# A change to a kernel

A Trainium2 kernel in raw Bass. Each change is traced through the code before it is run; then its result is given, and at the end why.

## The inputs

From the reference program:

~~~python
D_MODEL = 1024
BATCH = 1
SEQ = 512
DEPTH = 1
DEC_BATCH = 8
DEC_SEQ = 4
PAST_LEN = 256
PAGE_SIZE = 128
HEAD_DIM = 64
N_HEADS = 12
ATTN_WIDTH = N_HEADS * HEAD_DIM
CONV_CH = D_MODEL - ATTN_WIDTH
CONV_GROUPS = CONV_CH // HEAD_DIM
CONV_WIDTH = 31
IN_COLS = 3 * ATTN_WIDTH + 2 * CONV_CH
DILATIONS = ((128, 1), (512, 4), (2048, 16))
MAX_WINDOW = 2048
BAND_BLOCK = 128
ROPE_THETA = 10000.0
ATTN_SCALE = HEAD_DIM ** -0.5
NEG_INF = -1e30
N_KEYS = 128
N_EXPERTS = N_KEYS * N_KEYS
PEER_HEADS = 8
PEER_TOPK = 16
D_QUERY = 256
HALF_Q = D_QUERY // 2
PEER_CHUNK = 256
RMS_EPS = 1e-6
LN_EPS = 1e-5
kernel_name = 'hymba_conformer_dilated_peer_step'
_drawn_inputs = setup_inputs
def setup_inputs(seed: int = 0) -> dict:
    key = jax.random.key(seed)
    ks = jax.random.split(key, 20)
    w_buf = min(MAX_WINDOW, PAST_LEN)
    def nrm(k, shape, s):
        return s * jax.random.normal(k, shape, jnp.float32)
    return {
        'x_prompt': nrm(ks[0], (BATCH, SEQ, D_MODEL), 1.0),
        'x_sample': nrm(ks[1], (DEC_BATCH, DEC_SEQ, D_MODEL), 1.0),
        'cache_k': nrm(ks[2], (DEPTH, DEC_BATCH, w_buf, N_HEADS, HEAD_DIM), 1.0),
        'cache_v': nrm(ks[3], (DEPTH, DEC_BATCH, w_buf, N_HEADS, HEAD_DIM), 1.0),
        'state_conv': nrm(ks[4], (DEPTH, DEC_BATCH, CONV_WIDTH - 1, CONV_CH), 0.5),
        'norm1_g': 1.0 + nrm(ks[5], (DEPTH, D_MODEL), 0.01),
        'w_in': nrm(ks[6], (DEPTH, D_MODEL, IN_COLS), D_MODEL ** -0.5),
        'conv_w': nrm(ks[7], (DEPTH, CONV_WIDTH, CONV_CH), CONV_WIDTH ** -0.5),
        'conv_b': nrm(ks[8], (DEPTH, CONV_CH), 0.01),
        'conv_ln_g': 1.0 + nrm(ks[9], (DEPTH, CONV_CH), 0.01),
        'conv_ln_b': nrm(ks[10], (DEPTH, CONV_CH), 0.01),
        'w_out': nrm(ks[11], (DEPTH, D_MODEL, D_MODEL), D_MODEL ** -0.5),
        'norm2_g': 1.0 + nrm(ks[12], (DEPTH, D_MODEL), 0.01),
        'w_query': nrm(ks[13], (DEPTH, D_MODEL, PEER_HEADS * D_QUERY), D_MODEL ** -0.5),
        'sub_keys1': nrm(ks[14], (DEPTH, N_KEYS, HALF_Q), HALF_Q ** -0.5),
        'sub_keys2': nrm(ks[15], (DEPTH, N_KEYS, HALF_Q), HALF_Q ** -0.5),
        'expert_u': nrm(ks[16], (DEPTH, N_EXPERTS, D_MODEL), D_MODEL ** -0.5),
        'expert_v': nrm(ks[17], (DEPTH, N_EXPERTS, D_MODEL), 0.5),
        'final_g': 1.0 + nrm(ks[18], (D_MODEL,), 0.01),
    }
def setup_inputs(seed=0):
    import zlib
    import numpy as np
    out = dict(_drawn_inputs(seed))
    spreads = {}
    factors = {'norm1_g': 3.192,
     'conv_ln_g': 71.48,
     'conv_ln_b': 69.843,
     'final_g': 190.852,
     'conv_b': 4.051,
     'norm2_g': 22.762}
    for name, (base, spread) in spreads.items():
        noise = np.random.default_rng([zlib.crc32(name.encode()), seed]).standard_normal(out[name].shape)
        drawn = base * np.exp(spread * noise) if base else spread * noise
        out[name] = __import__('jax').numpy.asarray(drawn.astype(out[name].dtype))
    for name, factor in factors.items():
        out[name] = (out[name] * factor).astype(out[name].dtype)
    return out
~~~

## The kernel

This version passes the check below. Parts that the changes do not touch are left out, as marked.

~~~python
from contextlib import ExitStack
import numpy as np
# ... lines 3 to 8 stand in the diff
ACT = mybir.ActivationFunctionType
AX_X = mybir.AxisListType.X
P = 128
D = 1024
KT = D // P
SEQ = 512
DEC_B, DEC_T = 8, 4
NS = DEC_B * DEC_T
T = SEQ + NS
HT = T // 2
# ... lines 19 to 23 left out
CH = D - AW
# ... lines 25 to 31 left out
SCALE = HD ** -0.5
RMS_EPS, LN_EPS = 1e-6, 1e-5
DILATIONS = ((128, 1), (512, 4), (2048, 16))
PH, TOPK, NK = 8, 16, 128
SLOTS = PH * TOPK
CPP = 16
PARTS = NK // CPP
CG = 4
GROUPS = CPP // CG
# ... lines 41 to 63 stand in the diff
    out, at, led, done = [], 0, 0, 0
    def lead(upto):
        nonlocal led
        while led < min(upto, count):
            if n + led in starts:
                out.append(("s", starts[n + led]))
            out.append(("h", n + led))
            led += 1
# ... lines 72 to 83 stand in the diff
def build_steps():
    out = []
    for gg in range(GROUPS):
        out += [x for x in group_steps(gg, True, False) if x[0] in "shb"]
    return out
def rope_tables():
    half = HD // 2
    inv = np.power(np.float32(10000.0), -np.arange(half, dtype=np.float32) * np.float32(2.0 / HD))
    pos = np.zeros((TILES, P), np.float32)
    pos[:4] = np.arange(SEQ, dtype=np.float32).reshape(4, P)
# ... lines 94 to 99 left out
def reach_count(dist):
    n = np.zeros(dist.shape, np.float64)
# ... lines 102 to 106 left out
def prompt_mask():
    t = np.arange(SEQ)
    m = added_mask(reach_count(t[:, None] - t[None, :]))
    return np.ascontiguousarray(m.reshape(4, P, SEQ).transpose(1, 0, 2))
# ... lines 111 to 123 left out
def project(nc, d, s):
    with ExitStack() as ctx:
        sb = lambda n, sh, dt=F32: ctx.enter_context(nc.sbuf_tensor(n, sh, dt))
        sem = lambda n: ctx.enter_context(nc.semaphore(n))
# ... lines 128 to 154 left out
        kept_stored, k_stored, v_stored, g_stored = (sem(x + "_stored") for x in ("kept", "k", "v", "g"))
        hist_zero = sem("hist_zero")
        ss_set = sem("ss_set")
        block = ctx.enter_context(nc.Block())
# ... lines 159 to 161 left out
        def _(sp):
            sp.dma_start(g1[:], d.g1).then_inc(tab_in, 16)
            sp.dma_start(xT[:, :, cols(0)], d.xT[:, :, cols(0)]).then_inc(x0_in, 16)
            for n in range(NCB):
                sp.dma_start(w[:, n], d.w_in[n]).then_inc(w_loaded[n], 16)
                if n == 1:
                    sp.dma_start(xT[:, :, P:T], d.xT[:, :, P:T]).then_inc(x_in, 16)
            sp.dma_start(gs[:, :, :, 0:TAPS - 1], d.state).then_inc(hist_in, 16)
            sp.dma_start(d.out_cs[:, 0:TAPS - 1 - DEC_T], d.state_rows[:, DEC_T:TAPS - 1]).then_inc(kept_stored, 16)
            for i in range(TILES):
                r = ROWS[i]
                sp.wait_ge(roped, i + 1)
                sp.dma_start(d.out_k[i * P:i * P + r], qkr[0:r, AW:]).then_inc(k_stored, 16)
                sp.wait_ge(evacuated, NCB * i + 9)
                sp.dma_start(d.out_v[i * P:i * P + r], v[0:r, i]).then_inc(v_stored, 16)
                if i >= 3:
                    sp.wait_ge(g_ready, i + 1)
                    if i == 3:
                        sp.dma_start(d.out_cp, g[P - (TAPS - 1):P]).then_inc(g_stored, 16)
                    else:
                        sp.dma_start(d.out_cs[:, TAPS - 1 - DEC_T:], g[0:NS]).then_inc(g_stored, 16)
            sp.wait_ge(kept_stored, 16)
            sp.wait_ge(k_stored, 16 * TILES)
            sp.wait_ge(v_stored, 16 * TILES)
            sp.wait_ge(g_stored, 32)
            sp.wait_ge(hist_in, 16)
        @block.scalar
        def _(act):
# ... lines 190 to 229 left out
        def _(dve):
# ... lines 231 to 234 left out
            def scale_x(a, b):
                nc.vector.tensor_tensor(xT[:, :, a:b], xT[:, :, a:b],
                                        spread(g1[:].rearrange("p (k o) -> p k o", o=1), [P, KT, b - a]),
                                        ALU.mult).then_inc(xg_ready, 1)
            scale_x(0, P)
            dve.wait_ge(squared, TILES)
            nc.vector.tensor_scalar(ss[:], ss[:], 1.0 / D, RMS_EPS, ALU.mult, ALU.add).then_inc(meaned, 1)
# ... lines 242 to 245 left out
            def rope(i):
# ... lines 247 to 253 left out
                for half in range(2):
                    sn = sin[0:r, i, half * 32:half * 32 + 32].rearrange("p (o e) -> p o e", o=1)
                    nc.vector.tensor_tensor(o4[:, :, half], x4[:, :, 1 - half], spread(sn, [r, n, HD // 2]),
                                            ALU.mult).then_inc(rot_ready, 1)
# ... lines 258 to 261 left out
                nc.vector.tensor_tensor(qkr[0:r].rearrange("p (h e) -> p h e", e=HD),
                                        qk[0:r].rearrange("p (h e) -> p h e", e=HD),
                                        spread(cs, [r, n, HD]), ALU.mult).then_inc(cos_ready, 1)
# ... lines 265 to 270 left out
                nc.vector.tensor_tensor(g[0:r], u1[0:r], sg[0:r], ALU.mult).then_inc(g_ready, 1)
# ... lines 272 to 291 left out
        def _(pe):
# ... lines 293 to 322 left out
def mix(nc, d, s):
# ... lines 324 to 331 left out
    with ExitStack() as ctx:
        sb = lambda n, sh, dt=F32: ctx.enter_context(nc.sbuf_tensor(n, sh, dt))
        sem = lambda n: ctx.enter_context(nc.semaphore(n))
# ... lines 335 to 371 left out
        gained, biased, sig_ready, gated = sem("gained"), sem("biased"), sem("sig_ready"), sem("gated")
        g_turned, g_taken = sem("g_turned"), sem("g_taken")
        block = ctx.enter_context(nc.Block())
        ident, qT, kT, v, gp, gs, catT = s.ident, s.qT, s.kT, s.v, s.gp, s.gs, s.catT
        @block.sync
        def _(sp):
            sp.dma_start(pmask[:], d.pmask).then_inc(mask_in, 16)
            sp.dma_start(smask[:], d.smask).then_inc(mask_in, 16)
            sp.dma_start(cw[:], d.conv_w).then_inc(conv_in, 16)
            sp.dma_start(cb[:], d.conv_b).then_inc(conv_in, 16)
            sp.dma_start(lng[:], spread(d.ln_g, [P, CH])).then_inc(ln_in, 16)
            sp.dma_start(lnb[:], spread(d.ln_b, [P, CH])).then_inc(ln_in, 16)
            for b in range(DEC_B):
                if b >= RING:
                    sp.wait_ge(summed, UP + b - RING + 1)
                sp.dma_start(ckT[:, b % RING], d.ckT[b]).then_inc(cache_in[b % RING], 16)
                sp.dma_start(cv[:, b % RING], d.cv[b]).then_inc(cache_in[b % RING], 16)
        @block.gpsimd
        def _(pool):
            nc.gpsimd.memset(qbd[:], 0.0).then_inc(qbd_zero, 1)
            pool.wait_ge(qbd_zero, 1)
            for j in range(PAIRS):
                for hh in range(2):
                    a, r0 = 64 * hh, 8 * j + 4 * hh
                    nc.gpsimd.tensor_copy(qbd[a:a + 64, :, j, r0:r0 + DEC_T],
                                          qT[a:a + 64, j, SEQ:T].rearrange("p (b t) -> p b t", t=DEC_T)
                                          ).then_inc(qbd_ready, 1)
        @block.tensor
        def _(pe):
# ... lines 401 to 432 left out
            def weigh(u):
# ... lines 434 to 469 left out
            for i in range(TILES):
                for c in range(2):
                    at = (i % 2) * CH + c * P
                    ins = pe.transpose(s_ps[i // 2][0:ROWS[i], at:at + P], y[:, c, cols(i)], ident[:])
                ins.then_inc(y_turned, 1)
            for i in range(TILES):
                r = ROWS[i]
                pe.wait_ge(gated, i + 1)
# ... lines 478 to 486 left out
        def _(act):
            def exp(u):
                r, n = rows(u), keys(u)
                act.wait_ge(neg_ready, u + 1)
                if u >= 3:
                    act.wait_ge(turned, u - 2)
                nc.scalar.activation(pr[0:r, u % 3, 0:n], sm[0:r, u % 3, 0:n], ACT.Exp, bias=nmx[0:r, u:u + 1],
                                     scale=SCALE, accum_out=den[0:r, u:u + 1]).then_inc(exped, 1)
            def copy(u):
                act.wait_ge(turned, u + 1)
                if u >= 3:
                    act.wait_ge(summed, u - 2)
                if u < UP:
                    n = keys(u)
                    nc.scalar.copy(prT[:, u % 3, 0:n], t_ps[u % 2][:, 0:n]).then_inc(copied, 1)
                else:
                    nc.scalar.copy(prT[:, u % 3, 0:2 * SROWS], t_ps[u % 2][:, 0:2 * SROWS])
                    nc.scalar.copy(prT[0:NS, u % 3, 2 * SROWS:3 * SROWS],
                                   t_ps[u % 2][0:NS, 2 * SROWS:3 * SROWS]).then_inc(copied, 1)
            for t in range(U + 2):
                if t < U:
                    exp(t)
                if t >= 2:
                    copy(t - 2)
            act.wait_ge(eps_added, 1)
            nc.scalar.activation(lr[:], lr[:], ACT.Sqrt).then_inc(rooted, 1)
            for i in range(TILES):
                act.wait_ge(biased, i + 1)
                nc.scalar.activation(ysig[0:ROWS[i], i], yn[0:ROWS[i], i], ACT.Sigmoid).then_inc(sig_ready, 1)
        @block.vector
        def _(dve):
            def row_max(u):
# ... lines 519 to 530 left out
                nc.vector.tensor_scalar(nmx[0:r, u:u + 1], mx[0:r, u:u + 1], -SCALE, None,
                                        ALU.mult).then_inc(neg_ready, 1)
            def inverse(u):
# ... lines 534 to 536 left out
                if u >= UP:
                    dve.wait_ge(rden_ready, u + 1)
                    nc.vector.tensor_scalar(pr[0:r, u % 3, 0:n], pr[0:r, u % 3, 0:n], rden[0:r, u:u + 1], None,
                                            ALU.mult).then_inc(scaled, 1)
            def norm(u):
                i, h = units[u]
                dve.wait_ge(summed, u + 1)
                if u < UP:
# ... lines 545 to 547 left out
                    nc.vector.tensor_scalar(attn[:, i % 2, h * HD:(h + 1) * HD], o_ps[u % 2][:, 0:HD],
                                            rden[:, u:u + 1], None, ALU.mult).then_inc(normed, 1)
# ... lines 550 to 603 left out
            for i in range(TILES):
                r = ROWS[i]
                nc.vector.tensor_scalar(yn[0:r, i], s_ps[i // 2][0:r, (i % 2) * CH:(i % 2 + 1) * CH],
                                        mv[0:r, i, 0:1], lr[0:r, i:i + 1], ALU.subtract, ALU.mult
                                        ).then_inc(centred, 1)
            dve.wait_ge(ln_in, 32)
            for i in range(TILES):
                r = ROWS[i]
                dve.wait_ge(centred, i + 1)
                nc.vector.tensor_tensor(yn[0:r, i], yn[0:r, i], lng[0:r], ALU.mult).then_inc(gained, 1)
            for i in range(TILES):
                r = ROWS[i]
                dve.wait_ge(gained, i + 1)
                nc.vector.tensor_tensor(yn[0:r, i], yn[0:r, i], lnb[0:r], ALU.add).then_inc(biased, 1)
            for i in range(TILES):
                r = ROWS[i]
                dve.wait_ge(sig_ready, i + 1)
                nc.vector.tensor_tensor(yn[0:r, i], yn[0:r, i], ysig[0:r, i], ALU.mult).then_inc(gated, 1)
            for i in range(TILES):
                r = ROWS[i]
# ... lines 624 to 629 stand in the diff
def choose(nc, d, s):
    with ExitStack() as ctx:
        sb = lambda n, sh, dt=F32: ctx.enter_context(nc.sbuf_tensor(n, sh, dt))
        sem = lambda n: ctx.enter_context(nc.semaphore(n))
        wo = sb("wo", [P, KT, D])
        x1 = sb("x1", [P, TILES, D])
        xr = sb("xr", [P, 2, D])
        g2 = sb("g2", [P, KT])
        ss = sb("ss2", [P, TILES])
        rt = sb("rt2", [P, TILES])
        wq = sb("wq", [P, 4, KT, P])
        keysT = sb("keysT", [P, 2, NK])
        qh = sb("qh", [P, 4, T])
        sc = sb("sc", [P, 2, TILES, 2, NK])
# ... lines 644 to 656 left out
        wf = sb("wf", [P, T])
        rest = sb("rest", [P, T])
        banks = [ctx.enter_context(nc.psum_tensor(f"bank{b}", [P, 512], F32)) for b in range(8)]
# ... lines 660 to 672 left out
        block = ctx.enter_context(nc.Block())
        ident, catT, h2T, e1T, e2T, w3 = s.ident, s.catT, s.h2T, s.e1T, s.e2T, s.w3
# ... lines 675 to 677 left out
        def _(sp):
            sp.dma_start(wo[:], d.w_out).then_inc(wo_in, 16)
            sp.dma_start(x1[:, 0:4], d.x[0:SEQ].rearrange("(i p) n -> p i n", p=P)).then_inc(x_in, 16)
            sp.dma_start(x1[0:NS, 4], d.x[SEQ:T]).then_inc(x_in, 16)
            sp.dma_start(g2[:], d.g2).then_inc(g2_in, 16)
            sp.dma_start(keysT[:], d.keysT).then_inc(keys_in, 16)
            sp.dma_start(iota[:], d.iota[:, 0:TOPK]).then_inc(iota_in, 16)
            def load(it):
                for b in range(4):
                    wait(sp, q_done, 4 * it + b - 3)
                    src = d.w_q[bass.ds(4 * it + b, 1)].rearrange("o p k n -> (o p) k n")
                    sp.dma_start(wq[:, b], src).then_inc(wq_in[b], 16)
            load(0)
            with sp.Fori(1, PH // 2) as it:
                load(it)
            sp.wait_ge(added, 2 * TILES)
            sp.dma_start(d.x1[0:SEQ].rearrange("(i p) n -> p i n", p=P), x1[:, 0:4]).then_inc(x1_stored, 16)
            sp.dma_start(d.x1[SEQ:T], x1[0:NS, 4]).then_inc(x1_stored, 16)
            sp.wait_ge(x1_stored, 32)
        @block.tensor
        def _(pe):
            def out_projection(i):
                for n in range(2):
                    b = 2 * (i % 2) + n
                    wait(pe, added, 2 * i + n - 3)
# ... lines 703 to 706 left out
            def turn(i):
                r = ROWS[i]
                pe.wait_ge(scaled, i + 1)
                for n in range(2):
                    b = 4 + 2 * (i % 2) + n
                    wait(pe, h_taken, 2 * i + n - 3)
# ... lines 713 to 725 left out
            def head(it, hh):
                for half in range(2):
                    b = 2 * hh + half
                    pe.wait_ge(wq_in[b], 16 * (it + 1))
                    for z in range(2):
                        q = 4 * it + b
                        wait(pe, q_taken, 2 * q + z - 3)
# ... lines 733 to 740 left out
                for i in range(TILES):
                    u = 5 * (2 * it + hh) + i
                    wait(pe, s_taken, u - 3)
# ... lines 744 to 763 left out
        def _(act):
# ... lines 765 to 775 left out
            def head(it, hh):
                for half in range(2):
                    b = 2 * hh + half
                    for z in range(2):
# ... lines 780 to 783 left out
                        nc.scalar.copy(qh[:, b, z * HT:(z + 1) * HT], banks[2 * half + z][:, 0:HT]).then_inc(q_taken, 1)
                for i in range(TILES):
# ... lines 786 to 789 left out
                    nc.scalar.copy(sc[0:r, hh, i].rearrange("p a n -> p (a n)"),
                                   banks[4 + (5 * hh + i) % 4][0:r, 0:2 * NK]).then_inc(s_taken, 1)
# ... lines 792 to 800 left out
        def _(pool):
# ... lines 802 to 837 left out
        def _(dve):
# ... lines 839 to 841 left out
            def take(i):
                r = ROWS[i]
                for n in range(2):
                    dve.wait_ge(x_turned, 2 * i + n + 1)
                    g = g2[:, 4 * n:4 * n + 4].rearrange("p (k o) -> p k o", o=1)
                    nc.vector.tensor_tensor(h2T[:, 4 * n:4 * n + 4, cols(i)],
                                            banks[4 + 2 * (i % 2) + n][:, 0:4 * r].rearrange("p (k t) -> p k t", t=r),
                                            spread(g, [P, 4, r]), ALU.mult).then_inc(h_taken, 1)
# ... lines 850 to 887 left out
            def search_sums(it, hh, i):
# ... lines 889 to 891 left out
                x, val, at = cand[0:r, hh, i], top[0:r, hh, i], ci[0:r, hh, i]
# ... lines 893 to 895 left out
                nc.vector.max_index(at[:, 0:8], val[:, 0:8], x).then_inc(top_step, 1)
# ... lines 897 to 901 left out
                nc.vector.max_index(at[:, 8:16], val[:, 8:16], x).then_inc(top_step, 1)
            def split(it, hh):
# ... lines 904 to 915 left out
                for lo, hi, r in ((0, 4, P), (4, 5, NS)):
                    dst = tops[0:r, lo:hi, bass.ds(n, 1)].rearrange("p i o k -> p i (o k)")
                    nc.vector.tensor_copy(dst, top[0:r, hh, lo:hi]).then_inc(tops_kept, 1)
            def hits(it, hh):
                n = 2 * it + hh
                for half in range(2):
                    dve.wait_ge(split_ready, 2 * (n + 1))
                    wait(dve, decoded, 2 * (2 * n + half - 1))
# ... lines 924 to 930 left out
            def decode(it, hh):
                n = 2 * it + hh
                for half in range(2):
                    for g, (lo, hi, r) in enumerate(((0, 4, P), (4, 5, NS))):
                        dve.wait_ge(picked, 4 * n + 2 * half + g + 1)
                        dst = ef[0:r, half, lo:hi, bass.ds(n, 1)].rearrange("p i o k -> p i (o k)")
                        nc.vector.tensor_reduce(dst, hit[0:r, half, lo:hi], AX_X, ALU.add).then_inc(decoded, 1)
# ... lines 938 to 963 left out
            for n, (lo, hi, r) in enumerate(parts):
                dve.wait_ge(sub_ready, n + 1)
                nc.vector.tensor_copy(tops[0:r, lo:hi], shift[0:r, lo:hi]).then_inc(shifted, 1)
            dve.wait_ge(gate_exp, 1)
            for lo, hi, r in parts:
                nc.vector.tensor_reduce(gsum[0:r, lo:hi], tops[0:r, lo:hi], AX_X, ALU.add).then_inc(gate_sum, 1)
            for n, (lo, hi, r) in enumerate(parts):
                dve.wait_ge(gate_sum, n + 1)
                nc.vector.reciprocal(gsum[0:r, lo:hi], gsum[0:r, lo:hi]).then_inc(gate_inv, 1)
            for n, (lo, hi, r) in enumerate(parts):
                dve.wait_ge(gate_inv, n + 1)
                for i in range(lo, hi):
                    inv = gsum[0:r, i].rearrange("p (h o) -> p h o", o=1)
                    ins = nc.vector.tensor_tensor(tops[0:r, i], tops[0:r, i], spread(inv, [r, PH, TOPK]), ALU.mult)
                ins.then_inc(gates, 1)
            dve.wait_ge(slot_turned, 1)
            for n, dst in enumerate((e1T, e2T, wf)):
                nc.vector.tensor_copy(dst[:, 0:SEQ], banks[n][:])
                nc.vector.tensor_copy(dst[:, SEQ:T], banks[3][:, n * NS:(n + 1) * NS]).then_inc(slot_taken, 1)
            dve.wait_ge(slot_taken, 3)
            nc.vector.tensor_copy(w3[:, 0], wf[:]).then_inc(w_step, 1)
            dve.wait_ge(w_step, 1)
            nc.vector.tensor_tensor(rest[:], wf[:], w3[:, 0], ALU.subtract).then_inc(w_step, 1)
            dve.wait_ge(w_step, 2)
            nc.vector.tensor_copy(w3[:, 1], rest[:]).then_inc(w_step, 1)
            dve.wait_ge(w_step, 3)
            nc.vector.tensor_tensor(w3[:, 2], rest[:], w3[:, 1], ALU.subtract).then_inc(w_step, 1)
def experts(nc, d, s):
# ... lines 992 to 1000 stand in the diff
        wsec = sb("wsec", [P, 2, 3, CPP, UT_MAX], BF16)
        iota_f = sb("iota_f", [P, NK])
        count_k = sb("count_k", [P, NK, TB], BF16)
        count_c = sb("count_c", [P, CPP, UT_MAX], BF16)
        a_ps = [ctx.enter_context(nc.psum_tensor(f"a_ps{b}", [P, 512], F32)) for b in range(4)]
        y_ps = [ctx.enter_context(nc.psum_tensor(f"y_ps{b}", [P, 512], F32)) for b in range(2)]
        g_ps = [ctx.enter_context(nc.psum_tensor(f"g_ps{b}", [P, 512], F32)) for b in range(2)]
        u_in = [sem(f"u_in{b}") for b in range(2)]
        v_in = [sem(f"v_in{b}") for b in range(2)]
        iota_in, consts = sem("iota_in"), sem("consts")
        a_done, acted, gated = sem("a_done"), sem("acted"), sem("gated")
        v_done, y_added = sem("v_done"), sem("y_added")
# ... lines 1013 to 1024 stand in the diff
            with eng.Fori(1, PARTS - 1) as part:
                for gg in range(GROUPS):
                    group(part, gg, True)
# ... lines 1028 to 1070 stand in the diff
                if unit_at[w] == n:
                    pe.wait_ge(w_ready, UPP * part + w + 1)
                pe.wait_ge(hot_ready, m + 1)
                wait(pe, built, m - 1)
                for t in range(TB):
                    out = g_ps[n % 2][:, t * 3 * CPP:(t + 1) * 3 * CPP].rearrange("p (w c) -> p w c", w=3)
                    ins = pe.matmul(out, hot[:, n % HOTS, :, t], wsec[:, w % 2, :, :, (n - unit_at[w]) * TB + t],
                                    start=True, stop=True)
                ins.then_inc(g_done, 1)
# ... lines 1080 to 1085 stand in the diff
                        activate(part, gg, *at)
                    if what == "v":
                        weigh(*before(part, gg), *at)
                    if what == "b":
                        gates(part + 1, *at)
            run_parts(pe, group)
            for m in range(KT):
                for z in range(2):
# ... lines 1094 to 1108 stand in the diff
            nc.vector.memset(yT[:], 0.0)
            iota = iota_f[:].rearrange("p (k o) -> p k o", o=1)
            nc.vector.tensor_copy(count_c[:], spread(iota[:, 0:CPP], [P, CPP, UT_MAX]))
            nc.vector.tensor_copy(count_k[:], spread(iota, [P, NK, TB])).then_inc(consts, 1)
            def one_hots(part, n):
                wait(dve, g_done, BPP * part + n - (HOTS - 1))
                dve.wait_ge(consts, 1)
                key = e1T[:, n * TB:(n + 1) * TB].rearrange("p (o t) -> p o t", o=1)
                nc.vector.tensor_tensor(hot[:, n % HOTS], count_k[:], spread(key, [P, NK, TB]), ALU.is_equal
                                        ).then_inc(hot_ready, 1)
            def second(part, w):
# ... lines 1120 to 1122 left out
                key = e2T[:, t0:t0 + n].rearrange("p (o t) -> p o t", o=1)
                if w == 0:
                    wait(dve, moved, part)
                wait(dve, w_ready, uw)
                dve.wait_ge(consts, 1)
                nc.vector.tensor_tensor(eq2[:, :, 0:n], count_c[:, :, 0:n], spread(key, [P, CPP, n]), ALU.is_equal
                                        ).then_inc(eq_ready, 1)
                wait(dve, g_done, BPP * part + (unit_at[w - 1] if w else unit_at[UPP - 1] - BPP))
                dve.wait_ge(eq_ready, uw + 1)
                for i in range(3):
                    wi = w3[:, i, t0:t0 + n].rearrange("p (o t) -> p o t", o=1)
                    ins = nc.vector.tensor_tensor(wsec[:, w % 2, i, :, 0:n], eq2[:, :, 0:n], spread(wi, [P, CPP, n]),
                                                  ALU.mult)
                ins.then_inc(w_ready, 1)
                if w == UPP - 1:
                    nc.vector.tensor_scalar(e2T[:], e2T[:], -float(CPP), None, ALU.add).then_inc(moved, 1)
            def take_gates(part, n):
                dve.wait_ge(g_done, BPP * part + n + 1)
                if n == 0:
                    wait(dve, v_done, 2 * KT * GROUPS * (part - 1))
                dve.wait_ge(consts, 1)
                src = g_ps[n % 2][:, 0:TB * 3 * CPP].rearrange("p (t w c) -> p t c w", t=TB, w=3)
                dst = gate[:, bass.ds(part % 2, 1), :, n * TB:(n + 1) * TB].rearrange("p o c t -> p t (o c)")
                nc.vector.tensor_reduce(dst, src, AX_X, ALU.add).then_inc(built, 1)
            def multiply(part, gg, c, z):
                q = 2 * (CG * (GROUPS * part + gg) + c) + z
# ... lines 1149 to 1156 stand in the diff
                dve.wait_ge(v_done, q + 1)
                acc = yT[:, m, z * HT:(z + 1) * HT]
                nc.vector.tensor_tensor(acc, acc, y_ps[z][:, 0:HT], ALU.add).then_inc(y_added, 1)
            def build(part, what, n):
                {"s": second, "h": one_hots, "b": take_gates}[what](part, n)
            for what, n in build_steps():
                build(0, what, n)
            def group(part, gg, do_build):
                for what, *at in steps(part, gg, do_build):
                    if what == "a":
# ... lines 1167 to 1173 stand in the diff
                for z in range(2):
                    add(PARTS - 1, GROUPS - 1, m, z)
def finish(nc, d, s):
    with ExitStack() as ctx:
        sb = lambda n, sh, dt=F32: ctx.enter_context(nc.sbuf_tensor(n, sh, dt))
        sem = lambda n: ctx.enter_context(nc.semaphore(n))
        x1 = sb("x1_back", [P, TILES, D])
        xo = sb("xo", [P, TILES, D])
        gf = sb("gf", [P, D])
        ss = sb("ss3", [P, TILES])
        rt = sb("rt3", [P, TILES])
        banks = [ctx.enter_context(nc.psum_tensor(f"f_ps{b}", [P, 512], F32)) for b in range(4)]
# ... lines 1186 to 1188 left out
        block = ctx.enter_context(nc.Block())
        ident, yT = s.ident, s.yT
        @block.sync
        def _(sp):
            sp.dma_start(x1[:, 0:4], d.x1[0:SEQ].rearrange("(i p) n -> p i n", p=P)).then_inc(x_in, 16)
            sp.dma_start(x1[0:NS, 4], d.x1[SEQ:T]).then_inc(x_in, 16)
            sp.dma_start(gf[:], spread(d.gf, [P, D])).then_inc(g_in, 16)
            for i in range(TILES):
                sp.wait_ge(done, i + 1)
                sp.dma_start(d.out_y[i * P:i * P + ROWS[i]], xo[0:ROWS[i], i]).then_inc(stored, 16)
            sp.wait_ge(stored, 16 * TILES)
        @block.tensor
        def _(pe):
            for i in range(TILES):
                for n in range(2):
                    q = 2 * i + n
                    wait(pe, added, q - 3)
                    for j in range(4):
                        ins = pe.transpose(banks[q % 4][0:ROWS[i], j * P:(j + 1) * P], yT[:, 4 * n + j, cols(i)],
                                           ident[:])
                    ins.then_inc(turned, 1)
        @block.scalar
        def _(act):
            for i in range(TILES):
                r = ROWS[i]
                act.wait_ge(added, 2 * (i + 1))
                nc.scalar.activation(xo[0:r, i], x1[0:r, i], ACT.Square, accum_out=ss[0:r, i:i + 1]
                                     ).then_inc(squared, 1)
                act.wait_ge(meaned, i + 1)
                nc.scalar.activation(rt[0:r, i:i + 1], ss[0:r, i:i + 1], ACT.Sqrt).then_inc(rooted, 1)
                act.wait_ge(inverted, i + 1)
                nc.scalar.activation(xo[0:r, i], x1[0:r, i], ACT.Copy, scale=rt[0:r, i:i + 1]).then_inc(scaled, 1)
        @block.vector
        def _(dve):
            dve.wait_ge(x_in, 32)
            dve.wait_ge(g_in, 16)
            def gain(i):
                r = ROWS[i]
                dve.wait_ge(scaled, i + 1)
                nc.vector.tensor_tensor(xo[0:r, i], xo[0:r, i], gf[0:r], ALU.mult).then_inc(done, 1)
            for i in range(TILES):
                r = ROWS[i]
                for n in range(2):
                    q = 2 * i + n
                    dve.wait_ge(turned, q + 1)
                    half = x1[0:r, i, n * 512:(n + 1) * 512]
                    nc.vector.tensor_tensor(half, half, banks[q % 4][0:r], ALU.add).then_inc(added, 1)
                dve.wait_ge(squared, i + 1)
                nc.vector.tensor_scalar(ss[0:r, i:i + 1], ss[0:r, i:i + 1], 1.0 / D, RMS_EPS, ALU.mult, ALU.add
                                        ).then_inc(meaned, 1)
                dve.wait_ge(rooted, i + 1)
                nc.vector.reciprocal(rt[0:r, i:i + 1], rt[0:r, i:i + 1]).then_inc(inverted, 1)
                if i:
                    gain(i - 1)
            gain(TILES - 1)
# ... lines 1244 to 1246 left out
def build(nc, d):
    with ExitStack() as ctx:
        def kept(stack, name, shape, dt=F32):
            return stack.enter_context(nc.sbuf_tensor(name, shape, dt))
        s = Names()
        s["ident"] = kept(ctx, "ident", [P, P])
        s["catT"] = s["yT"] = kept(ctx, "catT_then_yT", [P, KT, T])
        with ExitStack() as first:
            s["qT"] = kept(first, "qT", [P, PAIRS, T])
            s["kT"] = kept(first, "kT", [P, PAIRS, T])
            s["v"] = kept(first, "v", [P, TILES, AW])
            s["gp"] = kept(first, "gp", [P, 2, TAPS - 1 + SEQ])
# ... lines 1259 to 1265 stand in the diff
        choose(nc, d, s)
        experts(nc, d, s)
        finish(nc, d, s)
def kernel(x_prompt, x_sample, cache_k, cache_v, state_conv, norm1_g, w_in, conv_w, conv_b,
           conv_ln_g, conv_ln_b, w_out, norm2_g, w_query, sub_keys1, sub_keys2,
           expert_u, expert_v, final_g):
    import concourse.bacc as bacc
    from concourse.bass_utils import run_bass_kernel_spmd
# ... lines 1274 to 1276 left out
    x = np.concatenate([f(x_prompt).reshape(SEQ, D), f(x_sample).reshape(NS, D)])
    given = {
        "x": x,
        "xT": c(x.T.reshape(KT, P, T).transpose(1, 0, 2)),
        "g1": c(f(norm1_g).reshape(KT, P).T),
        "w_in": c(f(w_in)[0].reshape(KT, P, NCB, CB).transpose(2, 1, 0, 3)),
# ... lines 1283 to 1285 left out
        "state": c(f(state_conv)[0].transpose(2, 0, 1).reshape(2, P, DEC_B, TAPS - 1).transpose(1, 0, 2, 3)),
        "state_rows": c(f(state_conv)[0]),
        "ckT": c(f(cache_k)[0].reshape(DEC_B, PAST, PAIRS, P).transpose(0, 3, 2, 1)),
        "cv": c(f(cache_v)[0].reshape(DEC_B, 2, P, AW).transpose(0, 2, 1, 3)),
        "pmask": prompt_mask(),
        "smask": sample_mask(),
        "conv_w": c(f(conv_w)[0].T.reshape(2, P, TAPS).transpose(1, 0, 2)),
        "conv_b": c(f(conv_b)[0].reshape(2, P).T),
        "ln_g": c(f(conv_ln_g)[0].reshape(1, CH)),
        "ln_b": c(f(conv_ln_b)[0].reshape(1, CH)),
        "w_out": c(f(w_out)[0].reshape(KT, P, D).transpose(1, 0, 2)),
# ... lines 1297 to 1303 stand in the diff
    }
    outs = {
        "out_y": (T, D),
        "out_k": (T, AW),
        "out_v": (T, AW),
        "out_cp": (TAPS - 1, CH),
        "out_cs": (DEC_B, TAPS - 1, CH),
    }
    nc = bacc.Bacc("TRN2", target_bir_lowering=False, num_devices=1)
    d = Names()
    for name, a in given.items():
        d[name] = nc.dram_tensor(f"in_{name}", a.shape, F32, kind="ExternalInput").ap()
    for name, shape in outs.items():
        d[name] = nc.dram_tensor(name, shape, F32, kind="ExternalOutput").ap()
    d["x1"] = nc.dram_tensor("x1_kept", (T, D), F32, kind="Internal").ap()
    build(nc, d)
    r = run_bass_kernel_spmd(nc, [{f"in_{n}": a for n, a in given.items()}], core_ids=[0]).results[0]
    y, k, v = r["out_y"], r["out_k"], r["out_v"]
    heads = lambda a, b, t: a.reshape(1, b, t, NH, HD)
    return (y[:SEQ].reshape(1, SEQ, D), y[SEQ:].reshape(DEC_B, DEC_T, D),
            heads(k[:SEQ], 1, SEQ), heads(v[:SEQ], 1, SEQ), r["out_cp"].reshape(1, 1, TAPS - 1, CH),
            heads(k[SEQ:], DEC_B, DEC_T), heads(v[SEQ:], DEC_B, DEC_T),
            r["out_cs"].reshape(1, DEC_B, TAPS - 1, CH))
~~~

## The check

Each version is built for the chip and then run in the instruction-level simulator with its race detector on. The run must end, and the outputs must be finite and agree with the reference within bounds. A version can fail by a data race, a semaphore race, a deadlock, NaN or inf, wrong values, a read of memory that it has not written, or a refusal by the build. The simulator fills memory that was never written with NaN and refuses most reads of bytes that still belong to an earlier tile.

## Change 1, to the kernel above

~~~diff
--- before.py
+++ after.py
@@ -3,6 +3,7 @@
 import concourse.bass as bass
 from concourse import mybir
 F32 = mybir.dt.float32
+F32R = mybir.dt.float32r
 BF16 = mybir.dt.bfloat16
 U32 = mybir.dt.uint32
 ALU = mybir.AluOpType
@@ -41,23 +42,34 @@
 NG = PARTS * GROUPS
 TB = 8
 BPP = T // TB
-UNITS = ((6, 5), (5, 5, 5, 4), (5, 5, 5, 4), (5, 5, 5, 4))
+UNITS = ((4, 4), (5, 5, 5, 5), (5, 5, 5, 5), (5, 5, 5, 5))
 UPP = sum(len(g) for g in UNITS)
 UT_MAX = max(max(g) for g in UNITS) * TB
 HOTS = 4
+VS = 4
+VC = D // VS
 assert sum(map(sum, UNITS)) == BPP and UPP % 2 == 0 and BPP % HOTS == 0
-def group_steps(gg, build, weigh):
+def group_steps(gg, build, weigh, last=False):
     heavy = []
     for c in range(CG):
-        heavy += [("a", c, 0), ("a", c, 1)]
-        if weigh and (c == 0 or (c == 1 and gg)):
-            lo, hi = (0, KT) if gg == 0 else (KT // 2 * c, KT // 2 * (c + 1))
-            heavy += [("v", m, z) for m in range(lo, hi) for z in range(2)]
+        if not (last and c == CG - 1):
+            heavy.append(("u", c + 1))
+        heavy.append(("a", c, 0))
+        if c or weigh:
+            heavy.append(("p", c - 1, 1))
+        heavy += [("a", c, 1), ("p", c, 0)]
+        if weigh:
+            lo, hi = (c, c + 1) if gg else (2 * c, 2 * c + 2) if c < 2 else (VS, VS)
+            for m in range(lo, hi):
+                heavy.append(("w", m + 1))
+                heavy += [("v", m * KT // VS + k, z) for k in range(KT // VS) for z in range(2)]
+    if not weigh:
+        heavy.append(("w", VS))
     if not build:
         return heavy
     cost = {"a": 2, "v": 1}
-    skip = 0 if gg else 2 + 2 * KT * weigh
-    total = sum(cost[x[0]] for x in heavy[skip:])
+    skip = 0 if gg else 1 + max([i for i, x in enumerate(heavy) if x[0] == "v"], default=2)
+    total = sum(cost.get(x[0], 0) for x in heavy[skip:])
     n, w = sum(map(sum, UNITS[:gg])), sum(map(len, UNITS[:gg]))
     count = sum(UNITS[gg])
     starts = {n + sum(UNITS[gg][:k]): w + k for k in range(len(UNITS[gg]))}
@@ -72,12 +84,12 @@
     for i, step in enumerate(heavy):
         out.append(step)
         if i >= skip:
-            at += cost[step[0]]
+            at += cost.get(step[0], 0)
             while done < count and done * total < count * at:
                 lead(done + 3)
                 out.append(("b", n + done))
                 done += 1
-        else:
+        elif step[0] in "av":
             lead(2)
     assert done == count and led == count
     return out
@@ -624,6 +636,10 @@
                 dve.wait_ge(g_turned, i + 1)
                 nc.vector.tensor_copy(catT[:, PAIRS:KT, cols(i)],
                                       t_ps[i % 2][:, 0:2 * r].rearrange("p (c t) -> p c t", t=r)).then_inc(g_taken, 1)
+def over(nc, stack, name, name_r, shape):
+    at = -(-nc.sbuf_base // 32) * 32
+    return (stack.enter_context(nc.sbuf_tensor(name, shape, F32)),
+            nc.alloc_sbuf_tensor_at(name_r, shape, F32R, offset=at))
 def wait(eng, sem, value):
     if not (isinstance(value, int) and value <= 0):
         eng.wait_ge(sem, value)
@@ -992,9 +1008,13 @@
     with ExitStack() as ctx:
         sb = lambda n, sh, dt=F32: ctx.enter_context(nc.sbuf_tensor(n, sh, dt))
         sem = lambda n: ctx.enter_context(nc.semaphore(n))
-        gate = sb("gate", [P, 2, CPP, T])
-        u = sb("u", [P, 2, KT, CG, P])
-        vv = sb("vv", [P, 2, CG, D])
+        gate, p_high = over(nc, ctx, "gate", "p_high", [P, 2, CPP, T])
+        p_low = sb("p_low", [P, 2 * CG, T], F32R)
+        u, u_low = over(nc, ctx, "u", "u_low", [P, 2, KT, P])
+        u_high = sb("u_high", [P, 2, KT, P], F32R)
+        vv, v_low = over(nc, ctx, "vv", "v_low", [P, 2, CG, VC])
+        v_high = sb("v_high", [P, 2, CG, VC], F32R)
+        h_high = sb("h_high", [P, KT, T], F32R)
         gel = sb("gel", [P, 4, HT])
         hot = sb("hot", [P, HOTS, NK, TB], BF16)
         eq2 = sb("eq2", [P, CPP, UT_MAX], BF16)
@@ -1013,12 +1033,16 @@
         eq_ready, w_ready = sem("eq_ready"), sem("w_ready")
         hot_ready, moved = sem("hot_ready"), sem("moved")
         g_done, built = sem("g_done"), sem("built")
+        h_rounded, h_split = sem("h_rounded"), sem("h_split")
+        u_rounded, u_split = sem("u_rounded"), sem("u_split")
+        v_rounded, v_split = sem("v_rounded"), sem("v_split")
+        p_rounded, p_split = sem("p_rounded"), sem("p_split")
         block = ctx.enter_context(nc.Block())
-        h2T, e1T, e2T, w3, yT = s.h2T, s.e1T, s.e2T, s.w3, s.yT
+        h2T, h_low, e1T, e2T, w3, yT = s.h2T, s.h_low, s.e1T, s.e2T, s.w3, s.yT
         unit_of = [w for w, m in enumerate(m for g in UNITS for m in g) for _ in range(m)]
         unit_at = [unit_of.index(w) for w in range(UPP)]
-        def slab(par, c, z):
-            return gate[:, bass.ds(par, 1), c, z * HT:(z + 1) * HT].rearrange("p o t -> p (o t)")
+        def slab(tensor, par, c, z):
+            return tensor[:, bass.ds(par, 1), c, z * HT:(z + 1) * HT].rearrange("p o t -> p (o t)")
         def run_parts(eng, group):
             for gg in range(GROUPS):
                 group(0, gg, True)
@@ -1028,43 +1052,69 @@
             for gg in range(GROUPS):
                 group(PARTS - 1, gg, False)
         def steps(part, gg, build):
-            return group_steps(gg, build, not (isinstance(part, int) and part == 0 and gg == 0))
+            return group_steps(gg, build, not (isinstance(part, int) and part == 0 and gg == 0),
+                               isinstance(part, int) and part == PARTS - 1 and gg == GROUPS - 1)
+        def chunk(part, gg, c):
+            q = CG * (GROUPS * part + gg) + c
+            if c < 0:
+                part, gg = before(part, gg)
+            if c == CG:
+                part, gg = (part, gg + 1) if gg < GROUPS - 1 else (part + 1, 0)
+            return part, gg, c % CG, q
         def before(part, gg):
             return (part, gg - 1) if gg else (part - 1, GROUPS - 1)
         @block.sync
         def _(sp):
             sp.dma_start(iota_f[:], d.iota).then_inc(iota_in, 16)
+            def load_u(part, gg, c):
+                part, gg, c, q = chunk(part, gg, c)
+                wait(sp, a_done, 2 * (q - 1))
+                sp.dma_start(u[:, c % 2], d.uT[bass.ds(q, 1)].rearrange("o p k e -> (o p) k e")
+                             ).then_inc(u_in[c % 2], 16)
+            def load_v(part, gg, m):
+                g = GROUPS * part + gg
+                wait(sp, v_done, 2 * KT // VS * (VS * g + m - 1))
+                sp.dma_start(vv[:, m % 2], d.v[:, bass.ds(g, 1), :, m * VC:(m + 1) * VC
+                                               ].rearrange("p o c n -> p (o c) n")).then_inc(v_in[m % 2], 16)
             def group(part, gg, build):
-                g = GROUPS * part + gg
-                wait(sp, a_done, 2 * CG * (g - 1))
-                sp.dma_start(u[:, gg % 2], d.uT[bass.ds(g, 1)].rearrange("o p k c e -> (o p) k c e")
-                             ).then_inc(u_in[gg % 2], 16)
-                wait(sp, v_done, 2 * KT * (g - 1))
-                sp.dma_start(vv[:, gg % 2], d.v[:, bass.ds(g, 1)].rearrange("p o c n -> p (o c) n")
-                             ).then_inc(v_in[gg % 2], 16)
+                for what, *at in steps(part, gg, False):
+                    if what == "u":
+                        load_u(part, gg, *at)
+                    if what == "w":
+                        load_v(*before(part, gg), *at) if at[0] < VS else load_v(part, gg, 0)
+            load_u(0, 0, 0)
             run_parts(sp, group)
+            for m in range(1, VS):
+                load_v(PARTS - 1, GROUPS - 1, m)
         @block.tensor
         def _(pe):
             def activate(part, gg, c, z):
                 g = GROUPS * part + gg
                 q = 2 * (CG * g + c) + z
-                if c == 0 and z == 0:
-                    pe.wait_ge(u_in[gg % 2], 16 * (2 * part + gg // 2 + 1))
+                if z == 0:
+                    pe.wait_ge(u_split, CG * g + c + 1)
                 wait(pe, acted, q - 3)
+                half = slice(z * HT, (z + 1) * HT)
                 for k in range(KT):
-                    ins = pe.matmul(a_ps[2 * (c % 2) + z][:, 0:HT], u[:, gg % 2, k, c],
-                                    h2T[:, k, z * HT:(z + 1) * HT], start=(k == 0), stop=(k == KT - 1))
+                    for n, (x, y) in enumerate(((u_high, h_high), (u_high, h_low), (u_low, h_high))):
+                        ins = pe.matmul(a_ps[2 * (c % 2) + z][:, 0:HT], x[:, c % 2, k], y[:, k, half],
+                                        start=(k == 0 and n == 0), stop=(k == KT - 1 and n == 2))
                 ins.then_inc(a_done, 1)
             def weigh(part, gg, m, z):
                 g = GROUPS * part + gg
                 q = 2 * (KT * g + m) + z
+                of, at = m * P // VC, m * P % VC
+                if at == 0 and z == 0:
+                    pe.wait_ge(v_split, VS * g + of + 1)
                 if m == 0 and z == 0:
-                    pe.wait_ge(v_in[gg % 2], 16 * (2 * part + gg // 2 + 1))
-                    pe.wait_ge(gated, 2 * CG * (g + 1))
+                    pe.wait_ge(p_split, 2 * CG * (g + 1))
                 wait(pe, y_added, q - 1)
                 for c in range(CG):
-                    ins = pe.matmul(y_ps[z][:, 0:HT], vv[:, gg % 2, c, m * P:(m + 1) * P],
-                                    slab(part % 2, CG * gg + c, z), start=(c == 0), stop=(c == CG - 1))
+                    high = slab(p_high, part % 2, CG * gg + c, z)
+                    low = p_low[:, CG * (gg % 2) + c, z * HT:(z + 1) * HT]
+                    for n, (x, y) in enumerate(((v_high, high), (v_high, low), (v_low, high))):
+                        ins = pe.matmul(y_ps[z][:, 0:HT], x[:, of % 2, c, at:at + P], y,
+                                        start=(c == 0 and n == 0), stop=(c == CG - 1 and n == 2))
                 ins.then_inc(v_done, 1)
             def gates(part, n):
                 m, w = BPP * part + n, unit_of[n]
@@ -1080,6 +1130,7 @@
             for what, n in build_steps():
                 if what == "b":
                     gates(0, n)
+            pe.wait_ge(h_split, KT)
             def group(part, gg, build):
                 for what, *at in steps(part, gg, build):
                     if what == "a":
@@ -1094,15 +1145,72 @@
                     weigh(PARTS - 1, GROUPS - 1, m, z)
         @block.scalar
         def _(act):
+            def round_u(part, gg, c):
+                part, gg, c, q = chunk(part, gg, c)
+                act.wait_ge(u_in[c % 2], 16 * (2 * (GROUPS * part + gg) + c // 2 + 1))
+                nc.scalar.copy(u_high[:, c % 2], u[:, c % 2]).then_inc(u_rounded, 1)
+            def round_v(part, gg, m):
+                act.wait_ge(v_in[m % 2], 16 * (VS // 2 * (GROUPS * part + gg) + m // 2 + 1))
+                nc.scalar.copy(v_high[:, m % 2], vv[:, m % 2]).then_inc(v_rounded, 1)
+            def gelu(part, gg, c, z):
+                q = 2 * (CG * (GROUPS * part + gg) + c) + z
+                wait(act, p_split, q - 3)
+                act.wait_ge(a_done, q + 1)
+                nc.scalar.activation(gel[:, (2 * c + z) % 4], a_ps[2 * (c % 2) + z][:, 0:HT],
+                                     ACT.Gelu_apprx_tanh).then_inc(acted, 1)
+            def round_p(part, gg, c, z):
+                part, gg, c, q = chunk(part, gg, c)
+                act.wait_ge(gated, 2 * q + z + 1)
+                nc.scalar.copy(slab(p_high, part % 2, CG * gg + c, z), gel[:, (2 * c + z) % 4]
+                               ).then_inc(p_rounded, 1)
             def group(part, gg, build):
-                for c in range(CG):
-                    for z in range(2):
-                        q = 2 * (CG * (GROUPS * part + gg) + c) + z
-                        wait(act, gated, q - 3)
-                        act.wait_ge(a_done, q + 1)
-                        nc.scalar.activation(gel[:, (2 * c + z) % 4], a_ps[2 * (c % 2) + z][:, 0:HT],
-                                             ACT.Gelu_apprx_tanh).then_inc(acted, 1)
+                for what, *at in steps(part, gg, False):
+                    if what == "u":
+                        round_u(part, gg, *at)
+                    if what == "a":
+                        gelu(part, gg, *at)
+                    if what == "p":
+                        round_p(part, gg, *at)
+                    if what == "w":
+                        round_v(*before(part, gg), *at) if at[0] < VS else round_v(part, gg, 0)
+            for k in range(KT):
+                nc.scalar.copy(h_high[:, k], h2T[:, k]).then_inc(h_rounded, 1)
+            round_u(0, 0, 0)
             run_parts(act, group)
+            round_p(PARTS - 1, GROUPS - 1, CG - 1, 1)
+            for m in range(1, VS):
+                round_v(PARTS - 1, GROUPS - 1, m)
+        @block.gpsimd
+        def _(pool):
+            def low(part, whole, high, rounded, value):
+                pool.wait_ge(rounded, value)
+                return nc.gpsimd.tensor_tensor(part, whole, high.bitcast(F32), ALU.subtract)
+            def split_u(part, gg, c):
+                part, gg, c, q = chunk(part, gg, c)
+                low(u_low[:, c % 2], u[:, c % 2], u_high[:, c % 2], u_rounded, q + 1).then_inc(u_split, 1)
+            def split_v(part, gg, m):
+                low(v_low[:, m % 2], vv[:, m % 2], v_high[:, m % 2], v_rounded,
+                    VS * (GROUPS * part + gg) + m + 1).then_inc(v_split, 1)
+            def split_p(part, gg, c, z):
+                part, gg, c, q = chunk(part, gg, c)
+                wait(pool, v_done, 2 * KT * (GROUPS * part + gg - 1))
+                low(p_low[:, CG * (gg % 2) + c, z * HT:(z + 1) * HT], gel[:, (2 * c + z) % 4],
+                    slab(p_high, part % 2, CG * gg + c, z), p_rounded, 2 * q + z + 1).then_inc(p_split, 1)
+            def group(part, gg, build):
+                for what, *at in steps(part, gg, False):
+                    if what == "u":
+                        split_u(part, gg, *at)
+                    if what == "p":
+                        split_p(part, gg, *at)
+                    if what == "w":
+                        split_v(*before(part, gg), *at) if at[0] < VS else split_v(part, gg, 0)
+            for k in range(KT):
+                low(h_low[:, k], h2T[:, k], h_high[:, k], h_rounded, k + 1).then_inc(h_split, 1)
+            split_u(0, 0, 0)
+            run_parts(pool, group)
+            split_p(PARTS - 1, GROUPS - 1, CG - 1, 1)
+            for m in range(1, VS):
+                split_v(PARTS - 1, GROUPS - 1, m)
         @block.vector
         def _(dve):
             dve.wait_ge(iota_in, 16)
@@ -1149,8 +1257,8 @@
                 if gg == 0 and c == 0 and z == 0:
                     dve.wait_ge(built, BPP * (part + 1))
                 dve.wait_ge(acted, q + 1)
-                x = slab(part % 2, CG * gg + c, z)
-                nc.vector.tensor_tensor(x, x, gel[:, (2 * c + z) % 4], ALU.mult).then_inc(gated, 1)
+                x = gel[:, (2 * c + z) % 4]
+                nc.vector.tensor_tensor(x, x, slab(gate, part % 2, CG * gg + c, z), ALU.mult).then_inc(gated, 1)
             def add(part, gg, m, z):
                 q = 2 * (KT * (GROUPS * part + gg) + m) + z
                 wait(dve, y_added, q - 2 * KT + 1)
@@ -1167,7 +1275,7 @@
                         multiply(part, gg, *at)
                     elif what == "v":
                         add(*before(part, gg), *at)
-                    else:
+                    elif what in "shb":
                         build(part + 1, what, *at)
             run_parts(dve, group)
             for m in range(KT):
@@ -1259,7 +1367,7 @@
             s["gs"] = kept(first, "gs", [P, 2, DEC_B, TAPS - 1 + DEC_T])
             project(nc, d, s)
             mix(nc, d, s)
-        s["h2T"] = kept(ctx, "h2T", [P, KT, T])
+        s["h2T"], s["h_low"] = over(nc, ctx, "h2T", "h_low", [P, KT, T])
         s["e1T"] = kept(ctx, "e1T", [P, T], BF16)
         s["e2T"] = kept(ctx, "e2T", [P, T], BF16)
         s["w3"] = kept(ctx, "w3", [P, 3, T], BF16)
@@ -1297,7 +1405,7 @@
         "g2": c(f(norm2_g)[0].reshape(KT, P).T),
         "w_q": c(f(w_query)[0].reshape(KT, P, 2 * PH, P).transpose(2, 1, 0, 3)),
         "keysT": c(np.stack([f(sub_keys1)[0].T, f(sub_keys2)[0].T], 1)),
-        "uT": c(f(expert_u)[0].reshape(NK, NG, CG, KT, P).transpose(1, 4, 3, 2, 0)),
+        "uT": c(f(expert_u)[0].reshape(NK, NK, KT, P).transpose(1, 3, 2, 0)),
         "v": c(f(expert_v)[0].reshape(NK, NG, CG, D)),
         "gf": c(f(final_g).reshape(1, D)),
         "iota": np.tile(np.arange(NK, dtype=np.float32), (P, 1)),
~~~

### Trace

1. The diff by hunk.
- `F32R` dtype.
- `UNITS`, `VS=4`, `VC=256`, and `group_steps` with new kinds "u", "p", "w" and a `last` flag.
- Lead and build pacing with `cost.get`.
- `over`: an F32 tensor plus an F32R tensor at the same offset.
- Experts' buffers: gate/p_high, p_low, u/u_low, u_high, vv/v_low, v_high, h_high.
- Eight new semaphores, `slab(tensor, ...)`, `steps`, `chunk`.
- SP `load_u`/`load_v`; PE three-term matmuls.
- ACT rounding copies; a new Pool stream of subtractions.
- DVE `multiply` now writes `gel`.
- `build` makes h2T/h_low; `uT` layout is per chunk.

2. Units. 8+20+20+20 = 68 = BPP, UPP = 14 is even, UT_MAX = 40. Does `wsec` reuse still hold? For w=0 the wait is `unit_at[13]-68` = 63-68 relative to the new part, so units 58..62 of the previous slot-0 section are finished. For other w it is unit_at[w-1], which covers section w-2. Does a lead run too far? With `lead(done+3)` the newest h is d+2 and waits for g_done d, already emitted. A section starting at d+2 needs g_done at most d+2-4. Both are behind the b steps.

3. Pacing. Part 0, gg 0: heavy begins u, a00, a01, p00, and skip = 1+2 = 3, so `lead(2)` runs at the two a's. With weigh and gg=0, skip lies past the last v. Zero-cost steps leave `at` unchanged, and `at` reaches total at the last a or v, so done reaches count. The asserts hold.

4. Space, bytes per partition. ident 512, yT 17408, h2T 17408, e1T+e2T 2176, w3 3264: 40768. gate 69632, p_low 17408, u and u_high 16384, vv and v_high 16384, h_high 17408: 177984. gel 4352, hot 8192, eq2 1280, wsec 7680, iota_f 512, count_k 2048, count_c 1280: 203328. The Trainium skill gives about 208 KiB usable, 212992. It fits by over 9 KiB.

5. `over`. Is `at` where the F32 tensor lands? Every listed size is a multiple of 32, and `at` is taken before the allocation with a round up to 32. If the allocator pads to 32 the addresses agree. The body of `alloc_sbuf_tensor_at` is not printed; this stays a small unknown.

6. u buffers. Chunk q uses slot q%2 (CG even). `wait(sp, a_done, 2 * (q - 1))`: q=0 and 1 skip, q=2 waits 2 (chunk 0 both halves), q=127 waits 252 (chunk 125). ACT waits u_in at 16*(2g + c//2 + 1): q=0 16, q=2 32, q=4 (g=1, c=0) 48. Each slot has one DMA outstanding, since the next waits on a_done that follows it. Can `u_high` be overwritten while PE or Pool reads it? ACT's wait on u_in chains back through SP to a_done, and PE had waited `u_split` q-2+1, after Pool's read. Ordered. Pool reads u and u_high, writes u_low in place after `u_rounded` q+1; each element is read and written at the same address.

7. `chunk` ends. c=4, gg=3 gives (part+1, 0, 0), q = CG*g+4. c=-1 at gg=0 gives (part-1, 3, 3), q = CG*g-1. With part=7, gg=3 `last` drops u(4), so no chunk 128 is loaded. All engines pass the same integer part, so the flag matches.

8. v buffers. Index V = VS*g+m, slot m%2. `wait(sp, v_done, 4*(V-1))` releases after V-2. v_in value 16*(2g + m//2 + 1): V=0 16, V=2 32, V=4 48. The first ("w", 4) in group 0 loads (0,0,0); group 1 then takes m=1,2,3 of `before` and its own 0. The final group loads (7,3,0) and the tails load 1..3 on SP, ACT and Pool. PE waits `v_split` 4g+of+1. Every quarter has one load, one round and one split.

9. h. ACT copies h2T[k] to h_high, then Pool writes h_low[k] over h2T[k] after `h_rounded` k+1. PE waits `h_split` KT before the first activate. h2T has no later F32 reader in the printed code.

10. gel and p. gelu q writes slot q%4 after p_split q-3, i.e. split q-4 done. DVE multiplies in place after `acted` q+1. ACT rounds after `gated` q+1 into p_high, which lies over the gate slab DVE has just read. Pool subtracts after `p_rounded` q+1. Order of p: first (0,0), then (0,1) in c=1, and so on; the last of group 31 is in the tail. Counts match 256 in all.

11. p_low slot gg%2. Pool waits v_done 16*(g-1), so weighs of group g-2 are finished. These are issued in group g-1, before group g's p(0,0). Weigh(g-1) reads the other slot.

12. gate reuse. `take_gates(part, 0)` waits v_done 64*(part-1), all weighs of parts up to part-2. That part's last split is covered because PE waited `p_split` 8*(g+1). In gg=0 b steps follow the last v, so no DVE wait precedes its own adds.

13. Deadlock by hand, gg=0, part=1 (g=4). SP: u1, w1, w2. w2 is V=14 and needs v_done 4*13, quarter 12 (m=0 of group 3). PE: a00, a01, then v0 needs p_split 32, v_split 13. ACT: round_u(1), gelu00, p(3,1) of group 3, gelu01, p00, round_v 1, round_v 2. Split 31 is delivered before round_v blocks. Quarter m=0 was loaded in group 3 as ("w",4). DVE: both multiplies, then adds, which free y_ps. So quarter 12 completes and w2 proceeds. Middle group, gg=2, c=2: w3 needs quarter m=1, issued by PE in c=1, whose adds come in DVE's c=1. No cycle. gelu(c,1) has q-2 already rounded, so its p_split q-3 is reachable. Tail: ACT round_p(…,3,1) first, then round_v(2) after quarter 0, fed by PE's tail weighs and DVE's tail adds.

14. Layout. uT is [j, d in tile, k tile, key], and `"o p k e -> (o p) k e"` gives [P, 8, 128]; the stationary slice is [d, key]. v is [key, g, c, D] cut to 256 columns, and `at:at+P` with at = 0 or 128 picks output tile m. Matches the old product.

15. Legality. Pool touches only SBUF, so the PSUM ban is met. Matmul operands are F32R on both sides, each written under an F32R name by ACT or Pool; `high.bitcast(F32)` is only a read. Output 272 columns fits a bank. PSUM groups start once (k=0, n=0 in `activate`; c=0, n=0 in `weigh`). The Trainium skill does not say whether Pool may write float32r; this remains open.

16. Values. high*high + high*low + low*high drops only low*low, small next to float32-like error. gate*gelu commutes. No routing choice depends on it.

17. Weighing. No fault was found. The riskiest access is p_high written over the gate slab, closed by `act.wait_ge(gated, 2 * q + z + 1)` before it and `wait(dve, v_done, 2 * KT * GROUPS * (part - 1))` after it. The remaining doubt is the builder's treatment of the aliased F32R tensors and Pool's F32R output. The forecast is a pass.

Verdict before the run: it passes the check (chance of passing: 80 in 100).

### Result

The version passed the check.

## Why change 1 passed

A near version deadlocked:

~~~text
DeadlockException: Deadlock detected!
simulate(): machine quiescent with 7 timeline(s) still parked — deadlock:
  Core 0: ACT waits for PE, PE waits for PL, PL waits for ACT.
  The program has branches, so an instruction said to be still to come may never run.
  Core 0: ACT is stuck at I-14303 (Activation, kernel.py:1157): a_done (Sem219) is 32 and must be >= 33. PE I-9118 (Matmult, kernel.py:1098) would add 1, but comes 24 instructions after I-19992, where PE is stuck; 63 more instructions would add to it.
[cut]
~~~

From that version to this one:

~~~diff
--- before.py
+++ after.py
@@ -1054,5 +1054,5 @@
         def steps(part, gg, build):
             return group_steps(gg, build, not (isinstance(part, int) and part == 0 and gg == 0),
-                               not build and gg == GROUPS - 1)
+                               isinstance(part, int) and part == PARTS - 1 and gg == GROUPS - 1)
         def chunk(part, gg, c):
             q = CG * (GROUPS * part + gg) + c
@@ -1085,4 +1085,6 @@
             load_u(0, 0, 0)
             run_parts(sp, group)
+            for m in range(1, VS):
+                load_v(PARTS - 1, GROUPS - 1, m)
         @block.tensor
         def _(pe):
@@ -1177,4 +1179,6 @@
             run_parts(act, group)
             round_p(PARTS - 1, GROUPS - 1, CG - 1, 1)
+            for m in range(1, VS):
+                round_v(PARTS - 1, GROUPS - 1, m)
         @block.gpsimd
         def _(pool):
@@ -1206,4 +1210,6 @@
             run_parts(pool, group)
             split_p(PARTS - 1, GROUPS - 1, CG - 1, 1)
+            for m in range(1, VS):
+                split_v(PARTS - 1, GROUPS - 1, m)
         @block.vector
         def _(dve):
~~~

The easiest place to break is a chunk load dropped or left out on SP, ACT and Pool while PE still counts on it. Those three call `steps(part, gg, False)` for every part. In this version `last` depends on the position alone: `isinstance(part, int) and part == PARTS - 1 and gg == GROUPS - 1`. So only chunk 128, which does not exist, is dropped.

The near version used `not build and gg == GROUPS - 1`. On those three engines that is true at gg 3 of every part, so ("u", 4) vanished and chunk 16 was never loaded, rounded or split. The message fits. `a_done` is 32, that is 16 chunks of two halves, and ACT needs 33 for the first `gelu` of part 1. PE likely parks on `pe.wait_ge(u_split, CG * g + c + 1)`, value 17. Pool, already at chunk 17, likely wants `u_rounded` 18, while ACT has made 17. The message gives the cycle of engines, not these two semaphores.

The near version also lacked the tails `load_v`, `round_v` and `split_v` for m = 1 to 3. PE would have stopped at the end on `v_split` 126, with 125 made (not run). The rule comes from the code: each value a consumer waits for needs its increment, in an order all producers reach.

On a chip. No chip run of this version is shown, and a pass in the simulator leaves that open.

The trace in hindsight. The forecast was right. Step 7 (`last` drops only chunk 128, with the same part on every engine) and step 8 (the tails) decided it. Step 13 walked the same part boundary where the near version stopped, but not that missing load. Step 2 is false at "waits for g_done d": the newest one-hot is n = d+2 and the wait is n - 3, so d-1. Steps 5 and 15 left open the address of the F32R alias, whose allocator body is not printed, and Pool's float32r output. The result settles both for the build and the simulator only.

To carry over. When several engines walk one generated step list with different arguments, check that a flag which drops a step that an engine acts on depends only on position, and count each produced chunk against the consumer's waits at the part boundary and in the tail.
